# A change to a kernel

A Trainium2 kernel in raw Bass. Each change is traced through the code before it is run; then its result is given, and at the end why.

## The inputs

From the reference program:

~~~python
D_MODEL = 2048
BATCH = 1
SEQ = 256
DEPTH = 1
MLA_HEADS = 8
MLA_NOPE = 128
MLA_ROPE = 64
MLA_V = 128
KV_RANK = 512
ROPE_THETA = 10000.0
MLA_WIDTH = MLA_HEADS * MLA_V
DIFF_HEADS = 8
DIFF_QK = 64
DIFF_V = 2 * DIFF_QK
DIFF_WIDTH = DIFF_HEADS * DIFF_V
Q_BLOCK = 128
EPS = 1e-6
NEG_INF = -1e30
SPLITS = (
    MLA_HEADS * (MLA_NOPE + MLA_ROPE),
    KV_RANK,
    MLA_ROPE,
    DIFF_HEADS * 2 * DIFF_QK,
    DIFF_HEADS * 2 * DIFF_QK,
    DIFF_WIDTH,
    MLA_WIDTH,
    DIFF_WIDTH,
    D_MODEL,
    D_MODEL,
)
IN_WIDTH = sum(SPLITS)
kernel_name = "hybrid_mla_diffattn_gated_block"
_drawn_inputs = setup_inputs
def setup_inputs(seed: int = 0) -> dict:
    key = jax.random.key(seed)
    ks = jax.random.split(key, 20)
    f32 = jnp.float32
    def w(k, shape, fan_in, mult=1.0):
        return jax.random.normal(k, shape, f32) * (mult * fan_in ** -0.5)
    def gain(k, shape):
        return 1.0 + 0.02 * jax.random.normal(k, shape, f32)
    x = jax.random.normal(ks[0], (BATCH, SEQ, D_MODEL), f32)
    c = jax.random.normal(ks[1], (BATCH, D_MODEL), f32)
    positions = jnp.broadcast_to(jnp.arange(SEQ, dtype=jnp.int32)[None, :], (BATCH, SEQ))
    return {
        "x": x,
        "c": c,
        "positions": positions,
        "w_ada": w(ks[2], (DEPTH, D_MODEL, 3 * D_MODEL), D_MODEL, 0.2),
        "b_ada": 0.01 * jax.random.normal(ks[3], (DEPTH, 3 * D_MODEL), f32),
        "g_pre": gain(ks[4], (DEPTH, D_MODEL)),
        "w_in": w(ks[5], (DEPTH, D_MODEL, IN_WIDTH), D_MODEL),
        "g_kv": gain(ks[6], (DEPTH, KV_RANK)),
        "w_ukv": w(ks[7], (DEPTH, KV_RANK, MLA_HEADS * (MLA_NOPE + MLA_V)), KV_RANK),
        "lambda_q1": 0.1 * jax.random.normal(ks[8], (DEPTH, DIFF_QK), f32),
        "lambda_k1": 0.1 * jax.random.normal(ks[9], (DEPTH, DIFF_QK), f32),
        "lambda_q2": 0.1 * jax.random.normal(ks[10], (DEPTH, DIFF_QK), f32),
        "lambda_k2": 0.1 * jax.random.normal(ks[11], (DEPTH, DIFF_QK), f32),
        "g_subln": gain(ks[12], (DEPTH, DIFF_V)),
        "w_o_mla": w(ks[13], (DEPTH, MLA_WIDTH, D_MODEL), MLA_WIDTH),
        "w_o_diff": w(ks[14], (DEPTH, DIFF_WIDTH, D_MODEL), DIFF_WIDTH),
        "w_out": w(ks[15], (DEPTH, D_MODEL, D_MODEL), D_MODEL),
        "g_post": gain(ks[16], (DEPTH, D_MODEL)),
    }
def setup_inputs(seed=0):
    import zlib
    import numpy as np
    out = dict(_drawn_inputs(seed))
    spreads = {}
    factors = {'b_ada': 4.638,
     'g_pre': 8.0,
     'g_kv': 8.0,
     'lambda_q1': 3.606,
     'lambda_k1': 193.784,
     'lambda_q2': 200.0,
     'g_subln': 143.095,
     'g_post': 80.458,
     'lambda_k2': 3.066}
    for name, (base, spread) in spreads.items():
        noise = np.random.default_rng([zlib.crc32(name.encode()), seed]).standard_normal(out[name].shape)
        drawn = base * np.exp(spread * noise) if base else spread * noise
        out[name] = __import__('jax').numpy.asarray(drawn.astype(out[name].dtype))
    for name, factor in factors.items():
        out[name] = (out[name] * factor).astype(out[name].dtype)
    return out
~~~

## The kernel

This version passes the check below. Parts that the changes do not touch are left out, as marked.

~~~python
from contextlib import ExitStack
import math
import concourse.bass as bass
from concourse import mybir
F32 = mybir.dt.float32
F32R = mybir.dt.float32r
BF16 = mybir.dt.bfloat16
I32 = mybir.dt.int32
ALU = mybir.AluOpType
ACT = mybir.ActivationFunctionType
AX_X = mybir.AxisListType.X
P = 128
D = 2048
SEQ = 256
TOK = SEQ // P
KT = D // P
CH = 512
HEADS = 8
NOPE = 128
ROPE = 64
# ... lines 21 to 26 left out
MLA_SCALE = (NOPE + ROPE) ** -0.5
DIFF_SCALE = DQK ** -0.5
# ... lines 29 to 31 left out
RING = 4
PIECE = 1024
# ... lines 34 to 37 left out
NVEC = 69
# ... lines 39 to 43 left out
def make_jobs():
# ... lines 45 to 48 left out
    for n in range(4):
        jobs += [("mm", n), ("wom", n)]
# ... lines 51 to 59 left out
    (5, ("vd", 1), (2, 3, 4, 5)), (5, ("gate", 3), (3, 4, 5)),
    (6, ("gate", 1), (3, 4, 5, 6)), (6, ("gate", 2), (4, 5, 6)),
    (7, ("ckv", 0), (4, 5, 6, 7)), (7, ("gate", 0), (5, 6, 7)),
]
# ... lines 64 to 69 stand in the diff
                 w_o_mla, w_o_diff, w_out, g_post, out):
    pieces = []
    start, end = {}, {}
    visit_end = []
    first_part = []
    for j in range(KT // 2):
        first_part.append([])
        here = [v for v, visit in enumerate(VISITS) if visit[0] == j]
        for ch in range(3):
            if ch < len(here):
                pairs = VISITS[here[ch]][2]
                for i in pairs:
                    first_part[j].append(len(pieces))
                    pieces.append((None, "early", here[ch], i, i == pairs[0], i == pairs[-1]))
# ... lines 84 to 90 left out
    for a, (kind, n) in enumerate(make_jobs(), start=3):
# ... lines 92 to 97 left out
    NP = len(pieces)
    first_piece = lambda kind, n: start[acc_of[kind, n]]
    last_piece = lambda kind, n: end[acc_of[kind, n]]
    def banks(a):
        return 6 if a is None else 2 * a if a < 3 else 2 * ((a + 1) % 2)
# ... lines 103 to 114 left out
    dve_after = {p: [] for p in range(-1, NP)}
    with ExitStack() as ctx:
        KB = 1024
# ... lines 118 to 129 left out
        w_hi = sb("w_hi", [P, RING, PIECE], F32R)
        w_lo = sb("w_lo", [P, RING, PIECE], F32R)
# ... lines 132 to 135 left out
        yg = sb("yg", [P, TOK, D], F32, r_h_hi)
# ... lines 137 to 139 left out
        xnT = sb("xnT", [P, KT, SEQ], F32, r_o_hi)
# ... lines 141 to 171 left out
        m_hi = sb("m_hi", [P, KT, SEQ], F32R, r_b)
        m_lo = sb("m_lo", [P, KT, SEQ], F32R, r_b + 16 * KB)
        stage = sb("stage", [P, TOK, CH], F32)
        tmp = sb("tmp", [P, CH], F32)
        ada_acc = sb("ada_acc", [P, 2, CH], F32)
# ... lines 177 to 188 left out
        ones = sb("ones", [P, P], F32)
# ... lines 190 to 194 left out
        mod_gain = sb("mod_gain", [P, KT], F32)
        mod_shift = sb("mod_shift", [P, KT], F32)
# ... lines 197 to 213 left out
        ps = ctx.enter_context(nc.psum_tensor("ps", [P, 8, CH], F32))
        def sem(name):
            return ctx.enter_context(nc.semaphore(name))
        raw_in = [sem(f"raw_in{i}") for i in range(RING)]
        ada_in = [sem(f"ada_in{i}") for i in range(RING)]
        gate_in = [sem(f"gate_in{i}") for i in range(2)]
        hi_done, lo_done, piece_used = sem("hi_done"), sem("lo_done"), sem("piece_used")
        x_in = [sem(f"x_in{t}") for t in range(TOK)]
        vec_in, pos_in, lam_ld = sem("vec_in"), sem("pos_in"), sem("lam_ld")
        consts = sem("consts")
        cols_T, cols_ready = sem("cols_T"), sem("cols_ready")
        x_sq, rstd_ready, xn_ready = sem("x_sq"), sem("rstd_ready"), sem("xn_ready")
        var_ready = sem("var_ready")
        xT_made, xT_copied = sem("xT_made"), sem("xT_copied")
        ada_used, ada_acc_ready, ada_summed, mod_ready = (
            sem("ada_used"), sem("ada_acc_ready"), sem("ada_summed"), sem("mod_ready"))
        h_hi_ready, h_lo_ready = sem("h_hi_ready"), sem("h_lo_ready")
        acc_read_act, acc_read_dve = sem("acc_read_act"), sem("acc_read_dve")
        tr_made, tr_copied = sem("tr_made"), sem("tr_copied")
        angles_ready, cossin_ready = sem("angles_ready"), sem("cossin_ready")
        lam_dots, lam_exps = sem("lam_dots"), sem("lam_exps")
        ckv_sq, ckv_scaled, ckv_hi, ckv_lo = sem("ckv_sq"), sem("ckv_scaled"), sem("ckv_hi"), sem("ckv_lo")
        scores_ready, scores_read, max_ready, exps_done = (
            sem("scores_ready"), sem("scores_read"), sem("max_ready"), sem("exps_done"))
        weights_ready = sem("weights_ready")
        pT_made, pT_copied = sem("pT_made"), sem("pT_copied")
        pv_done, head_sq, o_gated_ready = sem("pv_done"), sem("head_sq"), sem("o_gated_ready")
        oT_made, o_hi_ready, o_lo_ready = sem("oT_made"), sem("o_hi_ready"), sem("o_lo_ready")
        sig_ready, merged_ready = sem("sig_ready"), sem("merged_ready")
        mT_made, m_hi_ready, m_lo_ready = sem("mT_made"), sem("m_hi_ready"), sem("m_lo_ready")
        gate_used, gate_acc_ready, gate_summed, gg_ready, bias_in = (
            sem("gate_used"), sem("gate_acc_ready"), sem("gate_summed"), sem("gg_ready"), sem("bias_in"))
        x_again_in, out_ready, out_done = (
            sem("x_again_in"), sem("out_ready"), sem("out_done"))
        y_made = sem("y_made")
        y_squared = [sem(f"y_squared{t}") for t in range(TOK)]
        yg_ready = sem("yg_ready")
        y_root = sem("y_root")
        y_sums, root_ready = sem("y_sums"), sem("root_ready")
        silu_ready = sem("silu_ready")
# ... lines 254 to 259 stand in the diff
        block = ctx.enter_context(nc.Block())
        by_dve = [a for a in range(3, 3 + len(make_jobs())) if pieces[start[a]][1] in ("vd", "gate", "wom", "wod")]
        by_act = [a for a in range(3 + len(make_jobs())) if a not in by_dve]
        def dve_reads(kind, n):
            return by_dve.index(acc_of[kind, n]) + 1
        def wait_acc_read(eng, a):
            if a in by_dve:
                eng.wait_ge(acc_read_dve, by_dve.index(a) + 1)
            elif pieces[start[a]][1] == "wout":
                eng.wait_ge(yg_ready, TOK * (pieces[start[a]][2] + 1))
# ... lines 270 to 272 left out
        DIFF0 = first_piece("mm", 0) + 4
# ... lines 274 to 279 left out
        POOL_FROM = 3
        pool_parts = lambda j: max(0, j + 1 - POOL_FROM) * (KT // 2)
        ada_before = {}
        for j in range(KT // 2 - 1):
# ... lines 284 to 289 stand in the diff
            reads_h = min(k for k, p in enumerate(first_part[j])
                          if pieces[p][1] == "q" or pieces[p][3] == j)
            h_after[first_part[j][max(0, reads_h - 2)]] = j
        GATE0, GATE_STEP = first_piece("mm", 0) + 5, 3
        gate_parts_at = {GATE0 + GATE_STEP * k: (k,) for k in range(4 * (KT // 2))}
        gate_end = [GATE0 + GATE_STEP * (8 * n + 7) for n in range(4)]
        @block.sync
        def _(sp):
            for t in range(TOK):
                sp.dma_start(x_tok[:, t, :], x[0, t * P:(t + 1) * P, :]).then_inc(x_in[t], 16)
            sp.dma_start(vec_rows[V_C:V_C + KT, :], c[0, :].rearrange("(r n) -> r n", n=P)).then_inc(vec_in, 16)
            for row, n, v in ((V_SHIFT, KT, b_ada[0, 0:D]), (V_SCALE, KT, b_ada[0, D:2 * D]),
                              (V_GPRE, KT, g_pre[0, :]), (V_GKV, RANK // P, g_kv[0, :]),
                              (V_GSUB, 1, g_subln[0, :])):
                sp.dma_start(vec_rows[row:row + n, :], v.rearrange("(r n) -> r n", n=P)).then_inc(vec_in, 16)
            def load_ada(j, q):
                n = j * (KT // 2) + q
                if n >= RING:
                    sp.wait_ge(ada_used, n - RING + 1)
                    if n - RING >= POOL_FROM * (KT // 2):
                        sp.wait_ge(ada_used_pool, n - RING + 1 - POOL_FROM * (KT // 2))
                for s in range(2):
                    col = s * D + j * 2 * P
                    sp.dma_start(ada_ring[:, n % RING, :, s, :],
                                 w_ada[0, 2 * q * P:2 * (q + 1) * P, col:col + 2 * P]
                                 .rearrange("(t p) n -> p t n", p=P)).then_inc(ada_in[n % RING], 16)
            def load_gate(n, i):
                k = n * (KT // 2) + i
                if k >= 2:
                    sp.wait_ge(gate_used, k - 1)
                    sp.wait_ge(gate_used_pool, k - 1)
                else:
                    sp.wait_ge(pv_done, HEADS)
# ... lines 323 to 326 left out
            def load_bias_gain(n):
                if n == 0:
                    sp.wait_ge(o_gated_ready, HEADS)
                else:
                    sp.wait_ge(gg_ready, n)
# ... lines 332 to 337 left out
            for p, (a, kind, n, i, first, last) in enumerate(pieces):
                for j, q in ada_before.get(p, ()):
                    load_ada(j, q)
                if p >= RING:
                    sp.wait_ge(lo_done, p - RING + 1)
                dst = w_raw[:, p % RING, :]
                dst = dst.rearrange("p (t n) -> p t n", n=ROPE if kind == "kr" else CH)
                sp.dma_start(dst, piece_source(kind, n, i)).then_inc(raw_in[p % RING], 16)
                if p == 0:
                    sp.dma_start(pos_row[:, :], positions[0, :].partition_broadcast(P)).then_inc(pos_in, 16)
                    with nc.allow_non_contiguous_dma(reason="256 positions, once"):
                        sp.dma_start(pos_q[:, :], positions[0, :].rearrange("(t p) -> p t", p=P)).then_inc(pos_in, 16)
                    for k, v in enumerate((lambda_q1, lambda_k1, lambda_q2, lambda_k2)):
                        sp.dma_start(lam_in[:, k, :], v[0, :].partition_broadcast(P)).then_inc(lam_ld, 16)
                for k in gate_parts_at.get(p + 1, ()):
                    load_gate(k // (KT // 2), k % (KT // 2))
                    if k % (KT // 2) == 4:
                        load_bias_gain(k // (KT // 2))
                if kind == "wout" and n == 0 and i == 0:
# ... lines 357 to 368 stand in the diff
            pool.wait_ge(pool_step, 1)
            nc.gpsimd.affine_select(out=ident[:, :], in_=ident[:, :], compare_op=ALU.not_equal, fill=1.0,
                                    base=0, pattern=[[-1, P]], channel_multiplier=1).then_inc(consts, 1)
            nc.gpsimd.memset(power[:, :], -0.5).then_inc(pool_step, 1)
            nc.gpsimd.memset(ones[:, :], 1.0).then_inc(consts, 1)
# ... lines 374 to 376 left out
            for i, f in enumerate(ROPE_FREQ):
                fill = nc.gpsimd.memset(freq[:, i:i + 1], f)
            fill.then_inc(consts, 1)
            def inverse_root(k, need, count, width):
                pool.wait_ge(need, count)
                nc.gpsimd.tensor_scalar(variance[:, k, :], sumsq[:, k, :], 1.0 / width, EPS,
                                        ALU.mult, ALU.add).then_inc(var_ready, 1)
# ... lines 384 to 397 left out
            def add_odd_rows(ring, cc, fresh, used, count):
                if fresh:
                    nc.gpsimd.tensor_scalar(ada_acc[:, 1, :], ring, cc, None, ALU.mult).then_inc(used, 1)
                else:
# ... lines 402 to 405 left out
                    nc.gpsimd.tensor_tensor(ada_acc[:, 1, :], ada_acc[:, 1, :], ring, ALU.add).then_inc(used, 1)
            pool.wait_ge(cols_ready, 1)
            for n in range(POOL_FROM * (KT // 2), (KT // 2) ** 2):
# ... lines 409 to 411 left out
                pool.wait_ge(ada_in[n % RING], 32 * (n // RING + 1))
# ... lines 413 to 415 left out
            def head_root(h):
# ... lines 417 to 419 left out
                nc.gpsimd.tensor_scalar(variance[:, k, :], sumsq[:, k, :], 1.0 / P, EPS * SQ_SCALE ** 2,
                                        ALU.mult, ALU.add).then_inc(var_ready, 1)
# ... lines 422 to 426 left out
            def odd_gate_rows(k):
                n, i = k // (KT // 2), k % (KT // 2)
                pool.wait_ge(gate_in[k % 2], 16 * (k // 2 + 1))
                if i == 0 and n >= 1:
                    pool.wait_ge(gate_summed, n)
# ... lines 432 to 437 left out
            for t in range(TOK):
                pool.wait_ge(y_sums, t + 1)
                nc.gpsimd.tensor_scalar(variance[:, R_Y, t:t + 1], sumsq[:, R_Y, t:t + 1], 1.0 / D, EPS,
                                        ALU.mult, ALU.add).then_inc(var_ready, 1)
# ... lines 442 to 446 left out
            def run(eng):
                eng.wait_ge(tr_made, g + 1)
                act.copy(dst, ps[:, group_bank(g), 0:dst_size(dst)]).then_inc(tr_copied, 1)
# ... lines 450 to 455 left out
        def act_read(a, body):
            def run(eng):
                eng.wait_ge(piece_used, end[a] + 1)
                body(eng, banks(a)).then_inc(acc_read_act, 1)
# ... lines 460 to 477 left out
        def act_silu(n):
            def run(eng):
                if n == 0:
                    eng.wait_ge(early_read, len(VISITS))
                    eng.wait_ge(ada_used, (KT // 2) ** 2)
                    eng.wait_ge(ada_used_pool, pool_parts(KT // 2 - 1))
                else:
                    eng.wait_ge(acc_read_dve, dve_reads("gate", n))
                act.activation(silu_gate[:, n // 2, :, n % 2 * CH:(n % 2 + 1) * CH], gate_part_sum[:, n, :, :],
                               ACT.Silu).then_inc(silu_ready, 1)
# ... lines 488 to 491 left out
        def act_early(v):
            def run(eng):
                eng.wait_ge(piece_used, visit_end[v] + 1)
                act.copy(part_sum(VISITS[v][1]), ps[:, 6:8, :]).then_inc(early_read, 1)
# ... lines 496 to 537 left out
        def act_exps(m):
            def run(eng):
                eng.wait_ge(max_ready, m + 1)
                if m < HEADS:
                    if m >= 2:
                        eng.wait_ge(pT_made, m - 1)
                    for b, (lo, hi) in enumerate(((0, P), (P, KEYS))):
                        ins = act.activation(probs[:, m % 2, 0, lo:hi], ps[:, 4, lo:hi], ACT.Exp,
                                             bias=neg_max[:, m % 2, b:b + 1], scale=MLA_SCALE,
                                             accum_out=sums[:, m % 2, b:b + 1])
                else:
                    for b, (lo, hi) in enumerate(((0, P), (P, KEYS))):
                        for w in range(2):
                            s = 2 * b + w
                            ins = act.activation(probs[:, m % 2, w, lo:hi], probs[:, m % 2, w, lo:hi], ACT.Exp,
                                                 bias=neg_max[:, m % 2, s:s + 1], scale=DIFF_SCALE,
# ... lines 554 to 557 left out
            def run(eng):
                eng.wait_ge(pT_made, m + 1)
                if m >= 1:
                    eng.wait_ge(pv_done, m)
                act.copy(probsT[:, :], ps[:, 6, 0:KEYS]).then_inc(pT_copied, 1)
            return run
        def act_o_hi(m):
            def run(eng):
                eng.wait_ge(oT_made, m + 1)
                scale = 1.0 if m < HEADS else cols[:, NVEC:NVEC + 1]
                act.activation(o_hi[:, m, :], ps[:, 7, SEQ:2 * SEQ], ACT.Copy, scale=scale).then_inc(o_hi_ready, 1)
            return run
        def act_m_hi(n):
            def run(eng):
                eng.wait_ge(mT_made, n + 1)
                act.copy(m_hi[:, 4 * n:4 * n + 4, :], ps[:, 4:6, :]).then_inc(m_hi_ready, 1)
            return run
        def read_y(n):
            def body(eng):
                b = banks(acc_of["wout", n])
                for t in range(TOK):
                    if t == 0:
                        eng.wait_ge(y_made, n + 1)
                    else:
                        eng.wait_ge(piece_used, end[acc_of["wout", n]] + 1)
# ... lines 583 to 603 left out
        for k, (kind, n) in enumerate((("qd", 0), ("qd", 1), ("kd", 0), ("kd", 1))):
# ... lines 605 to 619 left out
        for k, (kind, n) in enumerate((("qd", 0), ("qd", 1), ("kd", 0), ("kd", 1))):
# ... lines 621 to 653 left out
        def _(eng):
            eng.wait_ge(x_in[0], 16)
            act.activation(xnT[:, 0:KT // 2, :].rearrange("p k s -> p (k s)"), x_tok[:, 0, :], ACT.Square,
                           accum_out=sumsq[:, R_X, 0:1]).then_inc(x_sq, 1)
            eng.wait_ge(x_sq, TOK)
            eng.wait_ge(cols_T, 1)
            act.copy(cols[:, 0:NVEC], ps[:, 7, 0:NVEC]).then_inc(cols_ready, 1)
            for g in range(KT // 2):
                eng.wait_ge(xT_made, g + 1)
# ... lines 663 to 674 stand in the diff
            eng.wait_ge(xT_copied, KT // 2)
            for p, (a, kind, n, i, first, last) in enumerate(pieces):
                eng.wait_ge(raw_in[p % RING], 16 * (p // RING + 1))
                if p >= RING:
                    eng.wait_ge(piece_used, p - RING + 1)
                act.copy(w_hi[:, p % RING, :], w_raw[:, p % RING, :]).then_inc(hi_done, 1)
                if p == first_part[3][5]:
# ... lines 682 to 692 left out
        def link(eng, ins):
            steps[0] += 1
            ins.then_inc(dve_step, 1)
            eng.wait_ge(dve_step, steps[0])
        def dve_rope(t, src, dst, heads):
            def run(eng):
                c_ = cos[:, t:t + 1, :].to_broadcast([P, heads, HALF])
                s_ = sin[:, t:t + 1, :].to_broadcast([P, heads, HALF])
                a, b = rot_a[:, 0:heads, :], rot_b[:, 0:heads, :]
                x1, x2 = src[:, :, 0:HALF], src[:, :, HALF:ROPE]
                dve.tensor_tensor(a, x1, c_, ALU.mult)
                link(eng, dve.tensor_tensor(b, x2, s_, ALU.mult))
                link(eng, dve.tensor_tensor(dst[:, :, 0:HALF], a, b, ALU.subtract))
                dve.tensor_tensor(a, x2, c_, ALU.mult)
                link(eng, dve.tensor_tensor(b, x1, s_, ALU.mult))
                link(eng, dve.tensor_tensor(dst[:, :, HALF:ROPE], a, b, ALU.add))
            return run
        def q_rope(t):
            def run(eng):
                if t == 0:
                    eng.wait_ge(acc_read_act, 3)
                    eng.wait_ge(cossin_ready, 1)
                src = q_tok[:, t, :].rearrange("p (h d) -> p h d", d=QH)[:, :, NOPE:QH]
                dve_rope(t, src, qr_tok[:, t, :, :], HEADS)(eng)
# ... lines 717 to 747 left out
            def run(eng):
                eng.wait_ge(scores_ready, h + 1)
                dve.reduce_max(maxes[:, h % 2, 0:1], ps[:, 4, 0:P], AX_X)
                link(eng, dve.reduce_max(maxes[:, h % 2, 1:2], ps[:, 4, P:KEYS], AX_X))
                if h >= 2:
                    eng.wait_ge(exps_done, h - 1)
                dve.tensor_scalar(neg_max[:, h % 2, 0:2], maxes[:, h % 2, 0:2], -MLA_SCALE, None,
                                  ALU.mult).then_inc(max_ready, 1)
            return run
        def add_early(v):
            def run(eng):
                job = VISITS[v][1]
                before = max(w for w in range(v) if VISITS[w][1] == job)
                eng.wait_ge(piece_used, visit_end[v] + 1)
                eng.wait_ge(early_read, before + 1)
                if job[0] == "ckv":
                    eng.wait_ge(h_lo_ready, KT // 2)
                dst = stage[:, :, :] if job[0] == "ckv" else part_sum(job)
                dve.tensor_tensor(dst, part_sum(job), ps[:, 6:8, :], ALU.add).then_inc(early_read, 1)
            return run
        def add_late(job):
            def run(eng):
                a = acc_of[job]
                eng.wait_ge(piece_used, end[a] + 1)
                eng.wait_ge(early_read, len(VISITS))
                part = part_sum(job)
                dst = part if job[0] == "gate" else v_diff[:, :, job[1] * CH:(job[1] + 1) * CH]
                dve.tensor_tensor(dst, part, ps[:, banks(a):banks(a) + TOK, :], ALU.add).then_inc(acc_read_dve, 1)
            return run
        def mla_out(h):
            def run(eng):
                eng.wait_ge(pv_done, h + 1)
                link(eng, dve.reciprocal(recip[:, h % 2, 0:2], sums[:, h % 2, 0:2]))
                if h == 0:
                    eng.wait_ge(silu_ready, 4)
                if h >= 1:
                    eng.wait_ge(oT_made, h)
                for t in range(TOK):
                    ins = dve.scalar_tensor_tensor(
                        out=o_gated[:, t, :], in0=ps[:, 7, t * P:(t + 1) * P], scalar=recip[:, h % 2, t:t + 1],
                        in1=silu_gate[:, 0, t, h * P:(h + 1) * P], op0=ALU.mult, op1=ALU.mult)
                ins.then_inc(o_gated_ready, 1)
            return run
        def dve_o_lo(m):
            def run(eng):
                src = ps[:, 7, SEQ:2 * SEQ]
                eng.wait_ge(o_hi_ready, m + 1)
                if m >= HEADS:
                    link(eng, dve.tensor_scalar(tmp[:, 0:SEQ], src, cols[:, NVEC:NVEC + 1], None, ALU.mult))
                    src = tmp[:, 0:SEQ]
                link(eng, dve.tensor_tensor(o_lo[:, m, :], src, o_hi[:, m, :].bitcast(F32), ALU.subtract))
                dve.memset(gain_tmp[:, 0:1], 0.0).then_inc(o_lo_ready, 1)
# ... lines 800 to 802 left out
            def run(eng):
                if m % 2 == h % 2 and m >= 2:
                    eng.wait_ge(pT_made, m - 1)
                eng.wait_ge(scores_ready, m + 1)
                dst = probs[:, m % 2, :, :]
                link(eng, dve.scalar_tensor_tensor(
                    out=dst, in0=dist[:, :].unsqueeze(1).to_broadcast([P, 2, KEYS]),
                    scalar=-SLOPES[h] / DIFF_SCALE, in1=ps[:, 4:6, 0:KEYS], op0=ALU.mult, op1=ALU.add))
                dve.tensor_reduce(maxes[:, m % 2, 0:2], dst[:, :, 0:P], AX_X, ALU.max).then_inc(scores_read, 1)
                link(eng, dve.tensor_reduce(maxes[:, m % 2, 2:4], dst[:, :, P:KEYS], AX_X, ALU.max))
                dve.tensor_scalar(neg_max[:, m % 2, :], maxes[:, m % 2, :], -DIFF_SCALE, None,
                                  ALU.mult).then_inc(max_ready, 1)
# ... lines 815 to 834 left out
        def head_squares(h):
            def run(eng):
                eng.wait_ge(pv_done, HEADS + h + 1)
                link(eng, dve.tensor_scalar(tmp[:, 0:SEQ], ps[:, 7, 0:SEQ], SQ_SCALE, SQ_CLAMP, ALU.mult, ALU.min))
                for t in range(TOK):
                    part = tmp[:, t * P:(t + 1) * P]
                    ins = dve.scalar_tensor_tensor(out=tmp[:, SEQ + t * P:SEQ + (t + 1) * P], in0=part, scalar=-SQ_CLAMP,
                                                   in1=part, op0=ALU.max, op1=ALU.mult,
                                                   accum_out=sumsq[:, R_HEAD + h, t:t + 1])
                ins.then_inc(head_sq, 1)
            return run
        def diff_out(h):
            def run(eng):
                eng.wait_ge(rstd_ready, R_HEAD + h + 1)
                eng.wait_ge(oT_made, HEADS + h)
                for t in range(TOK):
                    ins = dve.scalar_tensor_tensor(
                        out=o_gated[:, t, :], in0=ps[:, 7, t * P:(t + 1) * P], scalar=rstd[:, R_HEAD + h, t:t + 1],
                        in1=silu_gate[:, 1, t, h * P:(h + 1) * P], op0=ALU.mult, op1=ALU.mult)
                ins.then_inc(o_gated_ready, 1)
            return run
        def merge_mla(n):
            def run(eng):
                a = acc_of["wom", n]
                eng.wait_ge(piece_used, end[a] + 1)
                eng.wait_ge(acc_read_act, by_act.index(acc_of["mm", n]) + 1)
                for t in range(TOK):
                    ins = dve.tensor_tensor(merged[:, t, n * CH:(n + 1) * CH], ps[:, banks(a) + t, :],
                                            stage[:, t, :], ALU.mult)
                ins.then_inc(acc_read_dve, 1)
            return run
        def merge_diff(n):
            def run(eng):
                a = acc_of["wod", n]
                eng.wait_ge(piece_used, end[a] + 1)
                eng.wait_ge(acc_read_act, by_act.index(acc_of["md", n]) + 1)
                for t in range(TOK):
                    link(eng, dve.tensor_tensor(stage[:, t, :], ps[:, banks(a) + t, :], stage[:, t, :], ALU.mult))
                    part = merged[:, t, n * CH:(n + 1) * CH]
                    link(eng, dve.tensor_tensor(part, part, stage[:, t, :], ALU.add))
                dve.memset(gain_tmp[:, 0:1], 0.0).then_inc(acc_read_dve, 1)
            return run
        def dve_m_lo(n):
            def run(eng):
                eng.wait_ge(m_hi_ready, n + 1)
                dve.tensor_tensor(m_lo[:, 4 * n:4 * n + 4, :].rearrange("p (b k) s -> p b (k s)", b=2), ps[:, 4:6, :],
                                  m_hi[:, 4 * n:4 * n + 4, :].rearrange("p (b k) s -> p b (k s)", b=2).bitcast(F32),
                                  ALU.subtract).then_inc(m_lo_ready, 1)
            return run
        def add_rows(eng, src, cc, t, fresh, last, signal):
            if fresh:
                ins = dve.tensor_scalar(ada_acc[:, t, :], src, cc, None, ALU.mult)
            else:
                eng.wait_ge(*last)
                ins = dve.scalar_tensor_tensor(out=ada_acc[:, t, :], in0=src, scalar=cc, in1=ada_acc[:, t, :],
                                               op0=ALU.mult, op1=ALU.add)
            ins.then_inc(signal, 1)
        def gate_part(k):
            def run(eng):
                n, i = k // (KT // 2), k % (KT // 2)
                eng.wait_ge(gate_in[k % 2], 16 * (k // 2 + 1))
                if i == 0 and n >= 1:
                    eng.wait_ge(gate_summed, n)
# ... lines 898 to 903 stand in the diff
                eng.wait_ge(bias_in, 32 * (n + 1))
                link(eng, dve.tensor_tensor(tmp[:, :], ps[:, 6, :], bias_gain[:, 0, :], ALU.add))
                dve.tensor_tensor(post_gain[:, n * CH:(n + 1) * CH], tmp[:, :], bias_gain[:, 1, :],
                                  ALU.mult).then_inc(gg_ready, 1)
                eng.wait_ge(gg_ready, n + 1)
            return run
        def y_gain(n):
            def run(eng):
                a = acc_of["wout", n]
                eng.wait_ge(gg_ready, n + 1)
                if n == 0:
                    eng.wait_ge(piece_used, last_piece("md", 3) + 1)
                for t in range(TOK):
                    eng.wait_ge(y_squared[t], n + 1)
                    ins = dve.tensor_tensor(yg[:, t, n * CH:(n + 1) * CH], ps[:, banks(a) + t, :],
                                            post_gain[:, n * CH:(n + 1) * CH], ALU.mult)
                    ins.then_inc(yg_ready, 1)
                    if n == 3:
                        dve.tensor_reduce(sumsq[:, R_Y, t:t + 1], y_sq[:, t, :], AX_X, ALU.add).then_inc(y_sums, 1)
# ... lines 923 to 932 left out
        for a in by_dve:
            job = pieces[start[a]][1:3]
            if job[0] in ("vd", "gate"):
                dve_after[end[a] + 3].append(add_late(job))
        dve_after[group_at[G_CKV][1]].append(dve_ckv_lo)
        for h in range(HEADS):
            s, t, v, g = mla_at[h]
            dve_after[s + 4].append(mla_max(h))
            dve_after[v + 4].append(mla_out(h))
            dve_after[g + 4].append(dve_o_lo(h))
            s, t, v, g = diff_at[h]
            dve_after[s + 4].append(diff_scores(h))
            dve_after[s + 8].append(diff_weights(h))
            dve_after[v + 4].append(head_squares(h))
            dve_after[v + 5].append(diff_out(h))
            dve_after[g + 4].append(dve_o_lo(HEADS + h))
        for n in range(4):
# ... lines 950 to 955 stand in the diff
            for k in parts:
                dve_after[p].append(gate_part(k))
        @block.vector
        def _(eng):
            eng.wait_ge(x_in[1], 16)
            dve.scalar_tensor_tensor(out=xnT[:, KT // 2:KT, :].rearrange("p k s -> p (k s)"), in0=x_tok[:, 1, :],
# ... lines 962 to 966 left out
            def ada_part(j, q):
# ... lines 968 to 970 left out
                eng.wait_ge(ada_in[n % RING], 32 * (n // RING + 1))
                rows = [ada_ring[:, n % RING, t, :, :].rearrange("p s n -> p (s n)") for t in range(2)]
                cc = [cols[:, V_C + 2 * q + t:V_C + 2 * q + t + 1] for t in range(2)]
                if j < POOL_FROM:
                    add_rows(eng, rows[1], cc[1], 1, q == 0, (ada_odd, n), ada_odd)
# ... lines 976 to 981 stand in the diff
                dve.tensor_tensor(mod_shift[:, k:k + 2], ps[:, 6, 0:2], cols[:, V_SHIFT + k:V_SHIFT + k + 2], ALU.add)
                link(eng, dve.scalar_tensor_tensor(out=gain_tmp[:, 0:2], in0=ps[:, 6, 2:4], scalar=1.0,
                                                   in1=cols[:, V_SCALE + k:V_SCALE + k + 2],
                                                   op0=ALU.add, op1=ALU.add))
# ... lines 986 to 991 stand in the diff
                                  ALU.subtract).then_inc(h_lo_ready, 1)
            def angles():
                eng.wait_ge(pos_in, 32)
                eng.wait_ge(consts, 3)
# ... lines 996 to 1000 left out
                def turns(dst, src, turn):
                    link(eng, dve.tensor_scalar(dst, src, 1.0 / turn, ROUND_MAGIC, ALU.mult, ALU.add))
                    link(eng, dve.tensor_scalar(dst, dst, ROUND_MAGIC, None, ALU.subtract))
                def less(dst, k, part, src):
                    link(eng, dve.scalar_tensor_tensor(out=dst, in0=k, scalar=-part, in1=src, op0=ALU.mult, op1=ALU.add))
# ... lines 1006 to 1023 left out
                dve.tensor_reduce(lam_dot[:, :], lam_prod[:, :, :], AX_X, ALU.add).then_inc(lam_dots, 1)
            def distances():
                eng.wait_ge(consts, 6)
                link(eng, dve.tensor_copy(tmp[:, 0:SEQ], pos_row[:, :]))
                for lo, t, n in ((0, 0, P), (P, 1, SEQ)):
                    d_, n_ = dist[:, lo:lo + n], tmp[:, SEQ:SEQ + n]
# ... lines 1030 to 1032 left out
                for lo in (0, SEQ):
                    link(eng, dve.tensor_tensor(dist[:, lo:lo + P], dist[:, lo:lo + P], causal_far[:, :], ALU.add))
                eng.wait_ge(lam_exps, 1)
                link(eng, dve.scalar_tensor_tensor(out=lam[:, :], in0=lam_exp[:, 0:1], scalar=LAMBDA_INIT,
                                                   in1=lam_exp[:, 1:2], op0=ALU.add, op1=ALU.subtract))
            eng.wait_ge(rstd_ready, 1)
            for t in range(TOK):
# ... lines 1040 to 1048 stand in the diff
                if p == first_part[3][1]:
                    angles()
                if p == first_part[4][1]:
# ... lines 1052 to 1067 stand in the diff
        def _(pe):
            mm = nc.tensor.matmul
# ... lines 1070 to 1078 stand in the diff
                    pe.wait_ge(mod_ready, j)
                visits = sum(visit[0] < j for visit in VISITS)
# ... lines 1081 to 1089 stand in the diff
                if g == G_QN:
                    pe.wait_ge(acc_read_act, 3)
                    pe.wait_ge(early_read, len(VISITS))
                if g == G_QN + 3:
                    pe.wait_ge(kr_ready, 1)
                if g == G_QR:
                    pe.wait_ge(lo_done, PH1 + 6 + 1)
                if g == G_CKV:
                    pe.wait_ge(ckv_scaled, 1)
                if g == G_KR:
                    pe.wait_ge(lo_done, PH1 + 7 + 1)
# ... lines 1101 to 1165 left out
            def values(m):
# ... lines 1167 to 1176 left out
                mm(ps[:, 7, P:2 * P], lhsT=probsT[:, 2 * P:3 * P], rhs=v(1), start=False, stop=True).then_inc(pv_done, 1)
# ... lines 1178 to 1184 left out
            def transpose_merged(n):
                pe.wait_ge(acc_read_dve, dve_reads("wod", n))
                if n >= 1:
                    pe.wait_ge(m_lo_ready, n)
                for b in range(4):
                    for t in range(TOK):
                        ins = tr(ps[:, 4 + b // 2, b % 2 * SEQ + t * P:b % 2 * SEQ + (t + 1) * P],
# ... lines 1192 to 1204 stand in the diff
                for t in range(TOK):
                    ins = tr(ps[:, 7, t * ROPE:(t + 1) * ROPE], kr_raw[0:ROPE, t * P:(t + 1) * P], ident[0:ROPE, 0:ROPE])
                ins.then_inc(kr_turned, 1)
            pe_after[PH1 + 2].append(turn_kr)
# ... lines 1209 to 1223 left out
            for g in range(KT // 2):
                if g == 1:
                    pe.wait_ge(cols_ready, 1)
                if g >= 2:
                    pe.wait_ge(xT_copied, g - 1)
                for b in range(2):
                    for t in range(TOK):
                        k = 2 * g + b
                        ins = mm(ps[:, 6 + g % 2, b * SEQ + t * P:b * SEQ + (t + 1) * P],
# ... lines 1233 to 1239 stand in the diff
                    pe.wait_ge(h_lo_ready, i + 1)
                if kind == "early":
                    pe.wait_ge(h_lo_ready, i + 1)
                if kind == "early" and first:
                    pe.wait_ge(mod_ready, VISITS[n][0] + 1)
                    if n:
                        pe.wait_ge(early_read, n)
                if kind == "ukv" and n == 0 and first:
                    pe.wait_ge(ckv_lo, 2)
                if kind == "wom" and n == 0 and first:
                    pe.wait_ge(o_lo_ready, HEADS)
                if kind == "wod" and n == 0 and first:
# ... lines 1252 to 1256 left out
                pe.wait_ge(lo_done, p + 1)
                b0 = banks(a)
# ... lines 1259 to 1261 left out
                if kind == "kr":
                    o = ps[0:ROPE, b0, 0:SEQ]
                    for k in range(KT):
                        hi, lo = (w[:, p % RING, k * ROPE:(k + 1) * ROPE] for w in (w_hi, w_lo))
# ... lines 1266 to 1270 left out
                if kind == "wout" and last:
                    order.sort(key=lambda rt: rt[1])
                for r, t in order:
                    k = 2 * i + r + (HEADS if kind == "wod" else 0)
                    hi = w_hi[:, p % RING, r * wide:(r + 1) * wide]
                    lo = w_lo[:, p % RING, r * wide:(r + 1) * wide]
                    o = ps[:, b0 + t, 0:wide]
                    q = slice(t * P, (t + 1) * P)
                    mm(o, lhsT=s_hi[:, k, q], rhs=hi, start=first and r == 0, stop=False)
                    mm(o, lhsT=s_hi[:, k, q], rhs=lo, start=False, stop=False)
                    ins = mm(o, lhsT=s_lo[:, k, q], rhs=hi, start=False, stop=last and r == tiles - 1)
                    if kind == "wout" and last and (r, t) == (tiles - 1, 0):
                        ins.then_inc(y_made, 1)
# ... lines 1284 to 1289 stand in the diff
def kernel(**inputs):
    import numpy as _np
    import concourse.bacc as _bacc
    from concourse import mybir as _mybir
# ... lines 1294 to 1305 left out
~~~

## The check

Each version is built for the chip and then run in the instruction-level simulator with its race detector on. The run must end, and the outputs must be finite and agree with the reference within bounds. A version can fail by a data race, a semaphore race, a deadlock, NaN or inf, wrong values, a read of memory that it has not written, or a refusal by the build. The simulator fills memory that was never written with NaN and refuses most reads of bytes that still belong to an earlier tile.

## Change 1, to the kernel above

~~~diff
--- before.py
+++ after.py
@@ -64,6 +64,9 @@
 EARLY_PAIRS = {}
 for _, job, pairs in VISITS:
     EARLY_PAIRS[job] = EARLY_PAIRS.get(job, 0) + len(pairs)
+OUT_PARTS = [(0, slice(0, 512)), (0, slice(512, 1024)), (0, slice(1024, 2048)),
+             (1, slice(0, 1024)), (1, slice(1024, 2048))]
+LAST_GROUP = 3
 PIECES_OF = {"kr": 1, "ukv": 2, "wom": 4, "wod": 4}
 def hybrid_block(nc, x, c, positions, w_ada, b_ada, g_pre, w_in, g_kv, w_ukv,
                  lambda_q1, lambda_k1, lambda_q2, lambda_k2, g_subln,
@@ -254,6 +257,7 @@
         early_read = sem("early_read")
         kr_turned, kr_ready = sem("kr_turned"), sem("kr_ready")
         ada_used_pool, gate_used_pool = sem("ada_used_pool"), sem("gate_used_pool")
+        ada_joined, gate_joined = sem("ada_joined"), sem("gate_joined")
         ada_odd = sem("ada_odd")
         odd_products = sem("odd_products")
         dve_step, pool_step = sem("dve_step"), sem("pool_step")
@@ -284,6 +288,11 @@
             own = first_part[j]
             for q in range(KT // 2):
                 ada_before.setdefault(own[1 + q * (len(own) - 1) // (KT // 2)], []).append((j + 1, q))
+        join_after = {}
+        for p, parts in ada_before.items():
+            for j, q in parts:
+                if q == KT // 2 - 1 and j >= POOL_FROM:
+                    join_after[p] = j
         mod_after = {first_part[j][0]: j for j in range(KT // 2)}
         h_after = {}
         for j in range(KT // 2):
@@ -357,12 +366,10 @@
                     sp.wait_ge(piece_used, last_piece("md", 3) + 1)
                     for t in range(TOK):
                         sp.dma_start(x_again[:, t, :], x[0, t * P:(t + 1) * P, :]).then_inc(x_again_in, 16)
-            for k in range(2 * TOK):
-                t, half = k // 2, k % 2
+            for k, (t, part) in enumerate(OUT_PARTS):
                 sp.wait_ge(out_ready, k + 1)
-                sp.dma_start(out[0, t * P:(t + 1) * P, half * (D // 2):(half + 1) * (D // 2)],
-                             yg[:, t, half * (D // 2):(half + 1) * (D // 2)]).then_inc(out_done, 16)
-            sp.wait_ge(out_done, 16 * 2 * TOK)
+                sp.dma_start(out[0, t * P:(t + 1) * P, part], yg[:, t, part]).then_inc(out_done, 16)
+            sp.wait_ge(out_done, 16 * len(OUT_PARTS))
         @block.gpsimd
         def _(pool):
             nc.gpsimd.memset(ident[:, :], 0.0).then_inc(pool_step, 1)
@@ -663,12 +670,8 @@
                 act.copy(xnT[:, 2 * g:2 * g + 2, :], ps[:, 6 + g % 2, :]).then_inc(xT_copied, 1)
             def make_h_hi(j):
                 eng.wait_ge(mod_ready, j + 1)
-                if j >= 1:
-                    eng.wait_ge(h_lo_ready, j)
                 for b in range(2):
                     k = 2 * j + b
-                    act.activation(stage[:, 0, b * SEQ:(b + 1) * SEQ], xnT[:, k, :], ACT.Identity,
-                                   bias=mod_shift[:, k:k + 1], scale=mod_gain[:, k:k + 1])
                     ins = act.activation(h_hi[:, k, :], xnT[:, k, :], ACT.Identity,
                                          bias=mod_shift[:, k:k + 1], scale=mod_gain[:, k:k + 1])
                 ins.then_inc(h_hi_ready, 1)
@@ -898,6 +901,12 @@
                 add_rows(eng, gate_ring[:, k % 2, 0:CH], cols[:, V_C + 2 * i:V_C + 2 * i + 1], 0, i == 0,
                          (gate_used, k), gate_used)
             return run
+        def join_gate(n):
+            def run(eng):
+                eng.wait_ge(gate_used, (n + 1) * (KT // 2))
+                eng.wait_ge(gate_used_pool, (n + 1) * (KT // 2))
+                dve.tensor_tensor(ada_acc[:, 0, :], ada_acc[:, 0, :], ada_acc[:, 1, :], ALU.add).then_inc(gate_joined, 1)
+            return run
         def gate_finish(n):
             def run(eng):
                 eng.wait_ge(gate_summed, n + 1)
@@ -950,6 +959,7 @@
             dve_after[last_piece("wom", n) + 3].append(merge_mla(n))
             dve_after[last_piece("wod", n) + 3].append(merge_diff(n))
             dve_after[merge_at[n] + 4].append(dve_m_lo(n))
+            dve_after[gate_end[n] + 1].append(join_gate(n))
             dve_after[gate_end[n] + 4].append(gate_finish(n))
             dve_after[min(last_piece("wout", n) + 3, NP - 1)].append(y_gain(n))
         for p, parts in gate_parts_at.items():
@@ -976,6 +986,12 @@
                     add_rows(eng, rows[0], cc[0], 0, q == 0, (ada_used, n), ada_used)
                 else:
                     add_rows(eng, rows[0], cc[0], 0, q == 0, (ada_used, n), ada_used)
+            def join_sums(j):
+                eng.wait_ge(ada_used, (j + 1) * (KT // 2))
+                eng.wait_ge(ada_odd, min(j + 1, POOL_FROM) * (KT // 2))
+                if pool_parts(j):
+                    eng.wait_ge(ada_used_pool, pool_parts(j))
+                dve.tensor_tensor(ada_acc[:, 0, :], ada_acc[:, 0, :], ada_acc[:, 1, :], ALU.add).then_inc(ada_joined, 1)
             def modulation(j):
                 eng.wait_ge(ada_summed, j + 1)
                 k = 2 * j
@@ -986,6 +1002,15 @@
                 dve.tensor_tensor(mod_gain[:, k:k + 2], gain_tmp[:, 0:2], cols[:, V_GPRE + k:V_GPRE + k + 2],
                                   ALU.mult).then_inc(mod_ready, 1)
             def make_h_lo(j):
+                eng.wait_ge(mod_ready, j + 1)
+                eng.wait_ge(xT_copied, KT // 2)
+                if j >= 1:
+                    eng.wait_ge(h_lo_ready, j)
+                for b in range(2):
+                    k = 2 * j + b
+                    ins = dve.tensor_scalar(stage[:, 0, b * SEQ:(b + 1) * SEQ], xnT[:, k, :], mod_gain[:, k:k + 1],
+                                            mod_shift[:, k:k + 1], ALU.mult, ALU.add)
+                link(eng, ins)
                 eng.wait_ge(h_hi_ready, j + 1)
                 dve.tensor_tensor(h_lo[:, 2 * j:2 * j + 2, :].rearrange("p k s -> p (k s)"), stage[:, 0, :],
                                   h_hi[:, 2 * j:2 * j + 2, :].rearrange("p k s -> p (k s)").bitcast(F32),
@@ -1040,9 +1065,12 @@
                 dve.tensor_scalar(x_diag[:, t, :], ident[:, :], rstd[:, R_X, t:t + 1], None, ALU.mult).then_inc(xn_ready, 1)
             for q in range(KT // 2):
                 ada_part(0, q)
+            join_sums(0)
             for p, (a, kind, n, i, first, last) in enumerate(pieces):
                 for j, q in ada_before.get(p, ()):
                     ada_part(j, q)
+                    if q == KT // 2 - 1 and j < POOL_FROM:
+                        join_sums(j)
                 eng.wait_ge(hi_done, p + 1)
                 dve.tensor_tensor(w_lo[:, p % RING, :], w_raw[:, p % RING, :],
                                   w_hi[:, p % RING, :].bitcast(F32), ALU.subtract).then_inc(lo_done, 1)
@@ -1052,16 +1080,16 @@
                     distances()
                 for work in dve_after[p]:
                     work(eng)
+                if p in join_after:
+                    join_sums(join_after[p])
                 if p in mod_after:
                     modulation(mod_after[p])
                 if p in h_after:
                     make_h_lo(h_after[p])
             eng.wait_ge(x_again_in, 16 * TOK)
             eng.wait_ge(yg_ready, 4 * TOK)
-            for k in range(2 * TOK):
-                t, half = k // 2, k % 2
+            for t, part in OUT_PARTS:
                 eng.wait_ge(y_root, t + 1)
-                part = slice(half * (D // 2), (half + 1) * (D // 2))
                 dve.scalar_tensor_tensor(out=yg[:, t, part], in0=yg[:, t, part], scalar=rstd[:, R_Y, t:t + 1],
                                          in1=x_again[:, t, part], op0=ALU.mult, op1=ALU.add).then_inc(out_ready, 1)
         @block.tensor
@@ -1070,9 +1098,7 @@
             tr = nc.tensor.transpose
             sum_before = {first_part[j][-1]: j + 1 for j in range(KT // 2 - 1)}
             def ada_sum(j):
-                pe.wait_ge(ada_used, (j + 1) * (KT // 2))
-                if pool_parts(j):
-                    pe.wait_ge(ada_used_pool, pool_parts(j))
+                pe.wait_ge(ada_joined, j + 1)
                 if j == 0:
                     pe.wait_ge(xT_copied, KT // 2)
                 else:
@@ -1081,9 +1107,8 @@
                 if visits:
                     pe.wait_ge(early_read, visits)
                 for b in range(4):
-                    for t in range(2):
-                        ins = mm(ps[:, 6, b:b + 1], lhsT=ada_acc[:, t, b * P:(b + 1) * P], rhs=ones[:, 0:1],
-                                 start=t == 0, stop=t == 1)
+                    ins = mm(ps[:, 6, b:b + 1], lhsT=ada_acc[:, 0, b * P:(b + 1) * P], rhs=ones[:, 0:1],
+                             start=True, stop=True)
                 ins.then_inc(ada_summed, 1)
             def group(g):
                 bank = group_bank(g)
@@ -1192,13 +1217,11 @@
                                  merged[:, t, n * CH + b * P:n * CH + (b + 1) * P], ident[:, :])
                 ins.then_inc(mT_made, 1)
             def gate_sum(n):
-                pe.wait_ge(gate_used, (n + 1) * (KT // 2))
-                pe.wait_ge(gate_used_pool, (n + 1) * (KT // 2))
+                pe.wait_ge(gate_joined, n + 1)
                 if n >= 1:
                     pe.wait_ge(gg_ready, n)
                 pe.wait_ge(pT_copied, HEADS + sum(gate_end[n] > at[1] for at in diff_at))
-                mm(ps[:, 6, :], lhsT=ones[:, :], rhs=ada_acc[:, 0, :], start=True, stop=False)
-                mm(ps[:, 6, :], lhsT=ones[:, :], rhs=ada_acc[:, 1, :], start=False, stop=True).then_inc(gate_summed, 1)
+                mm(ps[:, 6, :], lhsT=ones[:, :], rhs=ada_acc[:, 0, :], start=True, stop=True).then_inc(gate_summed, 1)
             def turn_kr():
                 pe.wait_ge(acc_read_act, by_act.index(acc_of["kr", 0]) + 1)
                 pe.wait_ge(early_read, len(VISITS))
@@ -1233,7 +1256,7 @@
                                  lhsT=x_tok[:, t, k * P:(k + 1) * P], rhs=x_diag[:, t, :], start=True, stop=True)
                 ins.then_inc(xT_made, 1)
             ada_sum(0)
-            for p, (a, kind, n, i, first, last) in enumerate(pieces):
+            for p, (a, kind, n, i, first, last) in enumerate(pieces[:NP - LAST_GROUP]):
                 if p in sum_before:
                     ada_sum(sum_before[p])
                 if kind == "q" and n == 0:
@@ -1284,6 +1307,22 @@
                 ins.then_inc(piece_used, 1)
                 for work in pe_after[p]:
                     work()
+            tail = list(range(NP - LAST_GROUP, NP))
+            b0 = banks(pieces[-1][0])
+            for t in range(TOK):
+                q = slice(t * P, (t + 1) * P)
+                for p in tail:
+                    pe.wait_ge(lo_done, p + 1)
+                    for r in range(2):
+                        k = 2 * pieces[p][3] + r
+                        hi, lo = (w[:, p % RING, r * CH:(r + 1) * CH] for w in (w_hi, w_lo))
+                        mm(ps[:, b0 + t, :], lhsT=m_hi[:, k, q], rhs=hi, start=False, stop=False)
+                        mm(ps[:, b0 + t, :], lhsT=m_hi[:, k, q], rhs=lo, start=False, stop=False)
+                        ins = mm(ps[:, b0 + t, :], lhsT=m_lo[:, k, q], rhs=hi, start=False, stop=p == NP - 1 and r == 1)
+                    if t == TOK - 1:
+                        ins.then_inc(piece_used, 1)
+                    elif p == NP - 1:
+                        ins.then_inc(y_made, 1)
 _INS = ["x", "c", "positions", "w_ada", "b_ada", "g_pre", "w_in", "g_kv", "w_ukv",
         "lambda_q1", "lambda_k1", "lambda_q2", "lambda_k2", "g_subln",
         "w_o_mla", "w_o_diff", "w_out", "g_post"]
~~~

### Trace

1. The hunks in order.
 - Constants: `OUT_PARTS` (five output parts) and `LAST_GROUP = 3`.
 - Semaphores `ada_joined`, `gate_joined`; map `join_after`.
 - SP: the output loop runs over `OUT_PARTS`.
 - ACT `make_h_hi`: loses its write of `stage` and its wait on `h_lo_ready`.
 - DVE: new `join_gate`, hung at `gate_end[n] + 1`; new `join_sums`; `make_h_lo` now writes `stage` from `xnT`, `mod_gain`, `mod_shift`; the final loop runs over `OUT_PARTS`.
 - PE: `ada_sum` and `gate_sum` wait on the joined semaphores and read only `ada_acc[:, 0]` into bank 6; the main loop stops at `NP - 3`, and a tail runs the last three pieces token block by token block.

2. Output parts. DVE and SP walk the same list, so `out_ready` value k+1 belongs to part k. Block 0 gives columns 0–512, 512–1024, 1024–2048; block 1 gives 0–1024 and 1024–2048. Both blocks are covered once. DVE waits `y_root, t + 1`, and the final SP wait is 16·5 = 80 against five increments of 16. This closes by count.

3. Can `make_h_hi` lose `eng.wait_ge(h_lo_ready, j)`? That wait kept ACT from overwriting `stage` while DVE subtracted from it. ACT no longer writes `stage` here, and each `h_hi[:, k, :]` is a new slice. The remaining wait `mod_ready, j + 1` covers gain and shift.

4. The new `stage` producer in `make_h_lo(j)`.
 - `mod_ready, j + 1`: for j = 0, `modulation(0)` is called before `make_h_lo`, since `mod_after` uses index 0 of `first_part[j]`, `h_after` an index at or above it, and within one p the modulation comes first. No self-wait is left unmet.
 - `xT_copied, KT // 2` = 8 covers every ACT copy into `xnT`.
 - `h_lo_ready, j` completes the previous subtract, which read `stage`.
 - Two `tensor_scalar` calls fill columns 0–255 and 256–511, 512 in all, the width of `stage[:, 0, :]`; `link` waits on the second. Does the first lack its own wait? VectorE's queue is strict FIFO per the Trainium skill's PSUM page, and VectorE's page names a semaphore as what makes a same-engine read safe; the linked one is issued later on that same queue, so its completion stands behind the first.
 - The two pointer scalars are both F32; the skill requires two [P, 1] scalars in one instruction to have the same dtype.

5. Do values shift? `h_hi` comes from ACT's fused scale and bias, `stage` from DVE's multiply then add. `h_lo = stage - h_hi`, so hi plus lo rebuilds `stage`; the difference is about an fp32 rounding. The subtract has to follow `h_hi`, and `h_hi_ready, j + 1` stands before it.

6. `xnT` sits at `r_o_hi`, and DVE now reads it late. Can a later writer of that region overtake? `act_o_hi` waits `oT_made`, which PE raises only long after pieces gated by `h_lo_ready`; the last `h_lo_ready` follows the reads of `xnT`. The later use of `stage` by `add_early` for ckv waits `h_lo_ready, KT // 2`. Both close.

7. `join_sums(j)` counts. j = 0: `ada_used` 8, `ada_odd` min(1, 3)·8 = 8, no pool term. j = 2: 24, 24. j = 3: 32, 24, `pool_parts(3)` = 8. j = 7: 64, 24, 40. Pool covers n = 24..63, which is 40 increments. The producers match: odd rows on DVE for j < 3, Pool after.

8. Is the wait on Pool a cycle? Join j ≥ 3 comes at the p of q = 7, after DVE's own `ada_part` there. SP issued those loads at the same or an earlier p, needing only older `ada_used`, `ada_used_pool` and `lo_done, p - 4`. Pool then only needs data and whatever lines 409–411 wait for, which are left out. PE waits `ada_joined, j + 1` before `first_part[j'][-1]`, j' the slab before. For a slab of 11 pieces q = 7 falls at index 1 + 70//8 = 9; for one of 3 at 1 + 14//8 = 2, the last index. There `dve_after[p]` runs before the join for j ≥ 3, but `add_early` asks for a visit end, an early piece, and `ada_sum` itself already waits `early_read` for that slab's visits, so such a visit must end before that last piece. No cycle appears in the printed lines.

9. Reuse of `ada_acc`. The join reads rows 1 and rewrites rows 0. The next fresh write must follow PE's `ada_summed`; PE now goes through `ada_joined`, so any writer waiting for `ada_summed` also follows the join's read. That wait is in lines left out (409–411, 968–970). In the gate case it is printed: `gate_summed, n`. For n = 0 the gate loads wait `pv_done, HEADS`, later than the last modulation.

10. `join_gate(n)`: `gate_part` k = 8n + 7 is at `gate_end[n]`, the join one piece later, and part k = 8n + 8 at `gate_end[n] + 3`, `gate_finish` at +4. Thus DVE issues the join before anything that waits for `gate_summed`. Could other work at `gate_end + 1` depend on PE past `gate_sum`? Printed DVE items lag PE by three pieces or more. `gate_end[3]` is `first_piece("mm", 0)` + 98, inside the 128 pieces of mm to wout. The PE slot of `gate_sum` is in a left-out line.

11. Matmul flags: each bank 6 column is now one start/stop matmul; `gate_sum` likewise. Nothing accumulates across a cleared zero region. In-place add on identical addresses is elementwise.

12. The tail. Pieces NP−3..NP−1 are wout n = 3, i = 5, 6, 7, k = 10..15. i = 0..4 ran in the main loop, including the one with `start`, so `start=False` continues sums in banks b0 and b0+1. Ring: three pieces are held while RING is 4. For p = NP−1 ACT waits `piece_used` ≥ NP−4, satisfied by the main loop's NP−3 increments. DVE makes `lo_done` NP before `y_gain(3)` at `dve_after[NP - 1]`, since the lo subtract comes first. No deadlock there.

13. Tail signals. t = 0, p = NP−1 raises `y_made` once, the fourth; t = 1 raises `piece_used` three times, in piece order, giving NP. `read_y` for t = 0 reads bank b0 while PE writes b0+1: different banks, so no collision. PE matmuls complete in program order, so `y_made` covers earlier t = 0 writes. DVE reads after `y_squared[t]`, after ACT.

14. Skipped for the tail: `pe_after[p]` for the last three p, and the loop's conditional waits. The printed waits are for `n == 0 and first` or early kinds, and m was already read in full by wout n = 0. Whether anything hangs at those p is unprinted; attention and transposes are finished by then.

15. Weighing: no certain fault is found. The riskiest new access is the DVE read of `xnT` and write of `stage` in `make_h_lo`, closed by `eng.wait_ge(xT_copied, KT // 2)`, `eng.wait_ge(h_lo_ready, j)` and `link(eng, ins)`. The residual risk is slot order in left-out lines. The forecast is that the version passes.

Verdict before the run: it passes the check (chance of passing: 86 in 100).

### Result

The version passed the check.

## Why change 1 passed

A near version deadlocked:

~~~text
DeadlockException: Deadlock detected!
simulate(): machine quiescent with 7 timeline(s) still parked — deadlock:
  Core 0: DVE waits for an instruction of its own.
  Core 0: DVE is stuck at I-2685 (EventSemaphore, just before kernel.py:990): ada_used (Sem127) is 12 and must be >= 16. DVE I-2691 (TensorScalarPtr, kernel.py:888) would add 1, but comes 4 instructions after this wait, on the same engine; 51 more instructions would add to it.
[cut]
~~~

From that version to this one:

~~~diff
--- before.py
+++ after.py
@@ -289,5 +289,9 @@
             for q in range(KT // 2):
                 ada_before.setdefault(own[1 + q * (len(own) - 1) // (KT // 2)], []).append((j + 1, q))
-        join_after = {first_part[j - 1][-2]: j for j in range(1, KT // 2)}
+        join_after = {}
+        for p, parts in ada_before.items():
+            for j, q in parts:
+                if q == KT // 2 - 1 and j >= POOL_FROM:
+                    join_after[p] = j
         mod_after = {first_part[j][0]: j for j in range(KT // 2)}
         h_after = {}
@@ -1066,4 +1070,6 @@
                 for j, q in ada_before.get(p, ()):
                     ada_part(j, q)
+                    if q == KT // 2 - 1 and j < POOL_FROM:
+                        join_sums(j)
                 eng.wait_ge(hi_done, p + 1)
                 dve.tensor_tensor(w_lo[:, p % RING, :], w_raw[:, p % RING, :],
~~~

The change moves the wait for a slab's partial sums from PE onto DVE, the engine that itself raises `ada_used`. `join_sums(j)` asks for `(j + 1) * (KT // 2)`, so all eight `ada_part(j, q)` must stand earlier in DVE's stream. Here that holds by construction. For j below 3 the call follows q = 7 directly. For j of 3 or more, `join_after[p] = j` uses the very p that carries q = 7, after the parts of that p.

The near version fixed the place as `first_part[j - 1][-2]`. Its message says `ada_used` was 12 where 16 was needed: the wait of `join_sums(1)`, with eight parts of slab 0 and four of slab 1 issued. The position `own[1 + q * (len(own) - 1) // (KT // 2)]` gives just that for a first slab of three pieces, a length inferred from the 12: q = 0 to 3 fall at index 1, which is `[-2]`, and q = 4 to 7 at index 2. The missing increments lay behind the wait on the same engine, as the message states of I-2691. One plus 51 further increments makes 52, and 12 + 52 is the full 64. The deciding rule is in the code and the message: an in-order engine cannot wait for its own later increment.

On a chip. No chip run of this version is shown, and a pass in the simulator leaves that open.

The trace in hindsight. Steps 7 and 8 decided it: the counts agree with the producers, and the join stands at q = 7's piece; step 8's index 2 for a three-piece slab is where q = 7 falls, one piece after index 1, where the near version hung. Step 10 is false where it says "Printed DVE items lag PE by three pieces or more": `y_gain(3)` sits at `min(last_piece("wout", n) + 3, NP - 1)`, so its lag is 0. It does not reach the join, which stands at an earlier piece in DVE's stream. Step 14 is inexact where it limits the printed waits to `n == 0 and first` or early kinds: the wait under `if kind == "q" and n == 0:` has no `first`, though the tail holds no such piece. Steps 8, 9, 10 and 14 rested in part on left-out lines: the Pool and DVE fresh-write waits, the slot of `gate_sum`, and the `pe_after` entries of the tail. The pass settles these doubts for the simulator only.

To carry over. When a wait moves onto the in-order engine that also raises the semaphore, check for the shortest loop trip, here the three-piece slab, that every counted increment is issued before the wait.
